# A change to a kernel

A Trainium2 kernel in raw Bass for eight cores. Each change is traced through the code before it is run; then its result is given, and at the end why.

## The inputs

From the reference program:

~~~python
D_MODEL = 1024
BATCH = 8
SEQ = 2048
DEPTH = 1
CHUNK = 64
HEAD_DIM = 64
D_FF = 2816
EPS = 1e-6
NEG_INF = -1e30
H_A = 8
KV_A = 2
G_A = H_A // KV_A
WINDOW_A = 128
BACK_A = WINDOW_A // CHUNK
H_B = 8
BACK_B = 8
REL_CLIP = 128
N_REL = 2 * REL_CLIP + 1
QA = H_A * HEAD_DIM
KVA = KV_A * HEAD_DIM
QB = H_B * HEAD_DIM
D_IN = QA + 2 * KVA + 3 * QB
SPLITS = (QA, QA + KVA, QA + 2 * KVA, QA + 2 * KVA + QB, QA + 2 * KVA + 2 * QB)
D_MIX = QA + QB
N_MOD = 9
kernel_name = "hybrid_chunk_causal_swa_sink_relbias_macaron"
def setup_inputs(seed: int = 0) -> dict:
    key = jax.random.key(seed)
    ks = jax.random.split(key, 32)
    f32 = jnp.float32
    def w(k, shape, fan_in, mult=1.0):
        return jax.random.normal(k, shape, f32) * (mult * fan_in ** -0.5)
    def gain(k, n):
        return 1.0 + 0.05 * jax.random.normal(k, (DEPTH, n), f32)
    def bias(k, n):
        return 0.02 * jax.random.normal(k, (DEPTH, n), f32)
    return {
        "x": jax.random.normal(ks[0], (BATCH, SEQ, D_MODEL), f32),
        "c": jax.random.normal(ks[1], (BATCH, D_MODEL), f32),
        "w_ada": w(ks[2], (DEPTH, D_MODEL, N_MOD * D_MODEL), D_MODEL, 0.3),
        "b_ada": bias(ks[3], N_MOD * D_MODEL),
        "g_pre_ffn1": gain(ks[4], D_MODEL),
        "w_gate1": w(ks[5], (DEPTH, D_MODEL, D_FF), D_MODEL),
        "w_up1": w(ks[6], (DEPTH, D_MODEL, D_FF), D_MODEL),
        "w_down1": w(ks[7], (DEPTH, D_FF, D_MODEL), D_FF),
        "g_post_ffn1": gain(ks[8], D_MODEL),
        "g_pre_mix": gain(ks[9], D_MODEL),
        "w_in": w(ks[10], (DEPTH, D_MODEL, D_IN), D_MODEL),
        "b_in": bias(ks[11], D_IN),
        "sinks_a": jax.random.normal(ks[12], (DEPTH, H_A), f32),
        "rel_bias_b": 0.5 * jax.random.normal(ks[13], (DEPTH, H_B, N_REL), f32),
        "g_grp_a": gain(ks[14], QA),
        "g_grp_b": gain(ks[15], QB),
        "w_out": w(ks[16], (DEPTH, D_MIX, D_MODEL), D_MIX),
        "b_out": bias(ks[17], D_MODEL),
        "g_post_mix": gain(ks[18], D_MODEL),
        "g_pre_ffn2": gain(ks[19], D_MODEL),
        "w_gate2": w(ks[20], (DEPTH, D_MODEL, D_FF), D_MODEL),
        "w_up2": w(ks[21], (DEPTH, D_MODEL, D_FF), D_MODEL),
        "w_down2": w(ks[22], (DEPTH, D_FF, D_MODEL), D_FF),
        "g_post_ffn2": gain(ks[23], D_MODEL),
    }
~~~

## The kernel

This version passes the check below. Parts that the changes do not touch are left out, as marked.

~~~python
import numpy as np
from contextlib import ExitStack
import concourse.bass as bass
import concourse.mybir as mybir
from concourse.bass_utils import run_bass_kernel_spmd
F32 = mybir.dt.float32
BF16 = mybir.dt.bfloat16
AF = mybir.ActivationFunctionType
ALU = mybir.AluOpType
D = 1024
SEQ = 2048
DFF = 2816
NJ = DFF // 128
TPH = 8
NSLOT = 3
NFIRST = 7
# ... lines 17 to 22 stand in the diff
        self.cnt = {}
        self.last_w = {}
        self.readers = {}
# ... lines 26 to 31 stand in the diff
        if cur:
            self.reg_prev[region] = dict(cur)
            self.reg_cur[region] = {}
    def _need(self, eng, ev, needs):
        key, val = ev
        if self.known[eng].get(key, 0) >= val:
# ... lines 38 to 44 stand in the diff
            ev = self.last_w.get(r)
            if ev is not None:
                if eng == 'pe' and ev[0] == own:
                    continue
                self._need(eng, ev, needs)
        strict = eng != 'pe'
        for w in writes:
            ev = self.last_w.get(w)
# ... lines 53 to 84 left out
    idx = []
# ... lines 86 to 91 left out
    return np.array(idx, dtype=np.int64)
# ... lines 93 to 100 left out
    for ko, koff in enumerate((-1, 0)):
# ... lines 102 to 114 left out
def build_nc(stage=3, dbg=False):
    nc = bass.Bass("TRN2", target_bir_lowering=False)
    def din(name, shape, dt=F32):
        return nc.dram_tensor(name, list(shape), dt, kind="ExternalInput")
# ... lines 119 to 140 left out
    def sb(name, shape, dt):
        return es.enter_context(nc.sbuf_tensor(name, list(shape), dt))
    X = sb("X", [128, TPH, D], F32)
    HT = sb("HT", [128, 8, 1024], BF16)
    R1 = sb("R1", [128, 11264], F32)
    R2 = sb("R2", [128, 11264], F32)
# ... lines 147 to 151 left out
    GG = sb("GG", [128, 1024], F32)
# ... lines 153 to 155 left out
    XH = sb("XH", [128, 2, 1024], F32)
# ... lines 157 to 170 left out
    ST = sb("ST", [128, 128], F32)
    BHL = sb("BHL", [128, 1664], BF16)
    ONES = sb("ONES", [128, 128], BF16)
    PSALL = es.enter_context(nc.psum_tensor("psall", [128, 8, 512], F32))
# ... lines 175 to 193 left out
    QAT = R2b[:, 0:4096].rearrange("p (g t) -> p g t", t=1024)
    QBT = R2b[:, 4096:8192].rearrange("p (g t) -> p g t", t=1024)
    KBT = R2b[:, 8192:12288].rearrange("p (g t) -> p g t", t=1024)
    KAT = R2b[:, 12288:13312]
    VA = R2b[:, 13312:14352].rearrange("p (t e) -> p t e", e=130)
    VB = R2b[:, 14352:18512].rearrange("p (t e) -> p t e", e=520)
    NPT = 6
# ... lines 201 to 203 left out
    S = Sched()
# ... lines 205 to 212 left out
    ring_state = {'issued': 0, 'cycle': 0}
# ... lines 214 to 234 left out
    def ring_keys(i):
        assert ring_state['issued'] > i, (i, ring_state)
        return [("ring", ring_slot[i])] + slot_keys(ring_slot[i])
    def ring_release(i):
        ring_free[ring_slot[i]] = True
        ring_pump()
# ... lines 241 to 252 left out
    def plan_half(hf):
        plan = {}
        def add(tag, item, slot=None):
            plan[tag] = len(ring_items)
            ring_items.append(item)
            if slot is None:
                slot = ring_state['cycle']
                ring_state['cycle'] = (slot + 1) % NSLOT
            ring_slot.append(slot)
        def ada(i, hh, slot=None):
            add(("ada", i, hh), full(wada_d[2 * i + hh]), slot)
        for g in range(11):
            if hf == 0 and g in (8, 9):
                for n in ((0, 1) if g == 8 else (2, 3, 4, 5)):
                    ada(2 + n // 2, n % 2, 8 + n % 2)
            add(("gu", 0, g), full(wgu_d[0][g]), g if hf == 0 and 3 <= g < 8 else None)
# ... lines 269 to 275 stand in the diff
            add(("gu", 1, g), full(wgu_d[1][g]))
        for g in range(NFIRST):
            add(("gu", 1, g + 11), full(wgu_d[1][g]))
        if hf == 0:
            for n in range(4):
                r = (TPH + 2 * n) * 128
                add(("xp", n), xpair(x_d[r:r + 256, :].rearrange("(a p) d -> p a d", p=128)))
        return plan
    plans = [plan_half(0), plan_half(1)]
    def ps_key(i):
        return ("ps", i)
    def dma_sp(out, in_, writes, reads=(), ch=None, regions=()):
        S.op('sp', lambda e: e.dma_start(out=out, in_=in_), reads=reads, writes=writes,
             dma=ch, regions=regions)
    def x_load(t, r0, reads=()):
# ... lines 291 to 297 left out
        for n, (i, hh) in enumerate(((1, 0), (1, 1), (0, 0), (0, 1))):
# ... lines 299 to 337 left out
        for i, (dst, src, key) in enumerate(((MASK, maskB_d, ("qbp", 1)),
                                             (EB[:].rearrange("p a h q -> p (a h q)"), rbT_d, ("eb",)),
                                             (EA[:].rearrange("p a h q -> p (a h q)"), biasA_d, ("ea",)))):
# ... lines 341 to 347 left out
        bank = 7
        def fn(e):
            ins = None
            for cc in range(4):
                for k in range(8):
                    ins = e.matmul(PS[bank][:, cc:cc + 1], lhsT=lhs[:, k, cc * 128:(cc + 1) * 128],
                                   rhs=SC[:, k:k + 1], start=(k == 0), stop=(k == 7))
            return ins
# ... lines 356 to 361 left out
        idx = plans[0][("ada", i, hh)]
# ... lines 363 to 381 left out
    XBUF = [(XHB[:, 0, 0:1024], [("xh", 0)]), (XHB[:, 1, 0:1024], [("xh", 1)]),
            (YB[:], [("yb", 0), ("yb", 1)]), (SG1B, [("sg", 1)])]
    def rstd_act(c, c3):
        c2 = newst(1)
        S.op('act', lambda e: e.activation(out=ST[:, c2:c2 + 1], in_=ST[:, c:c + 1], func=AF.Sqrt, bias=EPSC[:, 0:1], scale=1.0),
             reads=[("st", c), ("epsc",)], writes=[("st", c2)])
        S.op('dve', lambda e: e.reciprocal(out=ST[:, c3:c3 + 1], in_=ST[:, c2:c2 + 1]),
             reads=[("st", c2)], writes=[("st", c3)])
    def rstd(c, c3, n=1):
# ... lines 391 to 397 stand in the diff
        front_scale(src, keys, xb, front_square(src, keys, root or rstd))
    def front_square(src, keys, root=rstd):
# ... lines 400 to 422 stand in the diff
        def fn(e):
            ins = None
            for k in range(8):
                bk, c0 = where(k)
# ... lines 427 to 433 stand in the diff
                     [("HT", t, k)], bk != bank)
    def start_block(s):
        for t in range(4):
            src, skeys = XBUF[t]
            front(X[:, t, :], [("X", t)], t, rstd_act)
            def fn(e, t=t, src=src):
                ins = None
                for k in range(8):
                    ins = e.transpose(out=PSB[:, k // 2, (k % 2) * 512 + t * 128:(k % 2) * 512 + (t + 1) * 128],
                                      in_=src[:, k * 128:(k + 1) * 128], identity=IDENTB[:])
                return ins
            S.op('pe', fn, reads=skeys + [("identb",)], writes=[ps_key(b) for b in range(4)])
    def start_block_evac(s):
        for k in range(8):
            mod_evac(s, k, HT[:, k, 0:512], PSB[:, k // 2, (k % 2) * 512:(k % 2) * 512 + 512], ps_key(k // 2),
# ... lines 449 to 471 stand in the diff
            if hf == 0:
                x_load(t, (TPH + t) * 128)
    def gu_order(n):
        o = [(g, jj, 0) for g in range(n) for jj in range(2)] + [(g, jj, 1) for g in range(n) for jj in range(2)]
        return o + [(g, jj, tb) for g in range(n, 11) for jj in range(2) for tb in range(2)]
# ... lines 477 to 479 left out
    def gu_phase(hf, f, order, hooks, after_g, wd_at):
        plan = plans[hf]
# ... lines 482 to 488 left out
        last = {}
        for i, (g, jj, tb) in enumerate(order):
            last[g] = i
        for i, (g, jj, tb) in enumerate(order):
# ... lines 493 to 501 left out
            def fn(e, rb=rb, jj=jj, tb=tb, bG=bG, bU=bU):
                ins = None
                for k in range(8):
                    e.matmul(PS[bG][:], lhsT=rb[:, k, jj * 128:(jj + 1) * 128],
                             rhs=HT[:, k, tb * 512:(tb + 1) * 512], start=(k == 0), stop=(k == 7))
                for k in range(8):
                    ins = e.matmul(PS[bU][:], lhsT=rb[:, k, 256 + jj * 128:256 + (jj + 1) * 128],
                                   rhs=HT[:, k, tb * 512:(tb + 1) * 512], start=(k == 0), stop=(k == 7))
                return ins
# ... lines 511 to 531 left out
                        def fn(e, t=t, hh=hh, bk=bk, g=g):
                            ins = None
                            for j in (2 * g, 2 * g + 1):
                                ins = e.matmul(PS[bk][:], lhsT=AT[:, t // 4, j, (t % 4) * 128:(t % 4 + 1) * 128],
                                               rhs=WD[:, j, hh * 512:(hh + 1) * 512], start=(j == 0), stop=(j == NJ - 1))
                            return ins
# ... lines 538 to 540 left out
                def fn(e, t=t, hh=hh, bk=bk):
                    ins = None
                    for j in range(NJ):
                        ins = e.matmul(PS[bk][:], lhsT=AT[:, t // 4, j, (t % 4) * 128:(t % 4 + 1) * 128],
                                       rhs=WD[:, j, hh * 512:(hh + 1) * 512], start=(j == 0), stop=(j == NJ - 1))
                    return ins
# ... lines 547 to 551 left out
    def mixer(hf):
        plan = plans[hf]
# ... lines 554 to 568 left out
        def proj_T(tag, g, dst3, gi, bcol, name, tb, bank):
            idx = plan[tag]
            slot = ring_slot[idx]
            def fn(e):
                ins = None
                for k in range(8):
                    ins = e.matmul(PS[bank][:], lhsT=RING[:, slot, k, g * 128:(g + 1) * 128],
# ... lines 576 to 582 stand in the diff
            idx = plan[tag]
            slot = ring_slot[idx]
            def fn(e):
                for k in range(8):
                    e.matmul(PS[bank][:], lhsT=HT[:, k, t * 128:(t + 1) * 128], rhs=RING[:, slot, k, 0:512],
# ... lines 588 to 594 stand in the diff
        def proj_VA(tag, t, bank):
            idx = plan[tag]
            slot = ring_slot[idx]
            def fn(e):
                for k in range(8):
                    e.matmul(PS[bank][:, 0:128], lhsT=HT[:, k, t * 128:(t + 1) * 128],
# ... lines 601 to 607 stand in the diff
        for v in (R2b[:, 18512:21584], QPX[:]):
            S.op('pool', (lambda e, v=v: e.memset(v, 0.0)), writes=[("qap", 0), ("qap", 1), ("qbp", 0), ("qbp", 1)],
                 regions=("R2",))
        S.op('pool', lambda e: e.memset(VA.rearrange("p t (h e) -> p t h e", e=65)[:, :, :, 64:65], 1.0),
             writes=[("vaones",)], regions=("R2",))
# ... lines 613 to 625 stand in the diff
                if tag == ("win", 1) and g == 2:
# ... lines 627 to 650 stand in the diff
                    ins = e.matmul(PS[bank][:], lhsT=RING[:, slot, k, part * 256 + jj * 128:part * 256 + (jj + 1) * 128],
# ... lines 652 to 658 stand in the diff
                S.op('dve', lambda e: e.scalar_tensor_tensor(out=SG[:, 1, :], in0=SG[:, 1, :], scalar=1.0, in1=PS[bank][:],
                                                             op0=ALU.add, op1=ALU.mult),
                     reads=[("sg", 1), ps_key(bank)], writes=[("sg", 1)])
            else:
                S.op('dve', lambda e: e.scalar_tensor_tensor(out=AT[:, 0, j, :], in0=SG[:, 1, :], scalar=0.5,
                                                             in1=PS[bank][:], op0=ALU.mult, op1=ALU.mult),
# ... lines 665 to 700 stand in the diff
            koA = [ko for ko in (-1, 0) if M + ko >= 0]
            koB = [ko for ko in (-4, -3, -2, -1, 0) if M + ko >= 0]
            lst = [("A", kv, ko) for kv in range(2) for ko in koA] + [("B", quad, ko) for ko in koB for quad in range(2)]
            for x, (kind, a, ko) in enumerate(lst):
                units.append((m, kind, a, ko, x, len(lst)))
        NU = len(units)
        SBANKS = (0, 1, 5)
        tyB = {0: 0, -1: 1, -2: 2, -3: 2, -4: 3}
        def kv_src(m, koff):
            mk = m + koff
            if mk >= 0:
                ka = KAT[:, mk * 128:(mk + 1) * 128]
                kb = lambda j: KBT[:, j, mk * 128:(mk + 1) * 128]
                kk = [("KAT", None, mk // 4)], [("KBT", j, mk // 4) for j in range(4)], [("VA", mk), ("vaones",)], [("VB", mk), ("vbones",)]
# ... lines 715 to 718 left out
            return ka, kb, VAP[:, pk, :], VBP[:, pk, :], [[("kvp", i)] for i in range(4)]
        def pads(m):
            qb_ = m % 2
            tl = slice(m * 128, (m + 1) * 128)
            qbv = QBP[qb_].rearrange("p (j r) q -> p j r q", r=2)
# ... lines 724 to 732 stand in the diff
            qb_ = m % 2
            sb_ = SBANKS[u % 3]
            pi = u % NPT
            if kind == "A":
                def fn(e):
                    e.matmul(PS[sb_][:], lhsT=IDENTB[:], rhs=EA[:, ko + 1, a * 4:(a + 1) * 4, :].rearrange("p h q -> p (h q)"),
                             start=True, stop=False)
                    return e.matmul(PS[sb_][:], lhsT=ka, rhs=QAP[qb_][:, a, :, :].rearrange("p g q -> p (g q)"),
                                    start=False, stop=True)
                rd = kk[0] + [("qap", qb_), ("ea",), ("identb",)]
            else:
                def fn(e):
                    ins = e.matmul(PS[sb_][:], lhsT=IDENTB[:],
                                   rhs=EB[:, tyB[ko], a * 4:(a + 1) * 4, :].rearrange("p h q -> p (h q)"),
                                   start=True, stop=False)
                    for jj in range(2):
                        j = a * 2 + jj
                        ins = e.matmul(PS[sb_][:, jj * 256:(jj + 1) * 256], lhsT=kb(j),
                                       rhs=QBP[qb_][:, 2 * j:2 * j + 2, :].rearrange("p h q -> p (h q)"),
# ... lines 752 to 758 stand in the diff
                pads(m + 1)
        started = set()
        def oslot(i, m):
            bank = 2 + i // 7
            first = (m, bank) not in started
            started.add((m, bank))
            return bank, (i % 7) * 65, first
        def pv_unit(u):
            m, kind, a, ko, x, n = units[u]
            ka, kb, va, vb, kk = kv_src(m, ko)
            pi = u % NPT
            slots = [oslot((8 if kind == "B" else 0) + 4 * a + i, m) for i in range(4)]
            def fn(e):
                ins = None
                for i in range(4):
                    bk, c, st_ = slots[i]
                    rhs = va[:, a * 65:(a + 1) * 65] if kind == "A" else vb[:, (4 * a + i) * 65:(4 * a + i + 1) * 65]
                    ins = e.matmul(PS[bk][:, c:c + 65], lhsT=PT[pi][:, i * 128:(i + 1) * 128], rhs=rhs, start=st_,
# ... lines 777 to 783 stand in the diff
            c = newst(16)
            stk = lambda c0, n: [("st", c0 + i) for i in range(n)]
            packs = ((2, 0, 7), (3, 7, 7), (4, 14, 2))
            for bk_, i0, nh in packs:
# ... lines 788 to 806 stand in the diff
            for grp in range(2):
# ... lines 808 to 814 stand in the diff
        def o_scale(m, v):
            yb = m % 2
            c5 = v["o"]
            for grp in range(2):
                S.op('dve', (lambda e, grp=grp: e.tensor_scalar(out=YB[:, grp * 512:(grp + 1) * 512],
# ... lines 820 to 840 stand in the diff
                def fn2(e, hh=hh):
                    for k in range(8):
                        e.matmul(PS[6 + hh][:], lhsT=HT[:, k, m * 128:(m + 1) * 128], rhs=WOUT[:, hh, k, :],
                                 start=(k == 0), stop=False)
# ... lines 845 to 977 stand in the diff
        load_gg(2)
        o = [(g, jj, 1) for g in range(NFIRST, NFIRST + 3) for jj in range(2)]
        o += [(10, jj, tb) for jj in range(2) for tb in range(2)]
        return o + [(g + 11, jj, 1) for g in range(NFIRST) for jj in range(2)]
    def save_kv():
        for i, (dst, src, keys) in enumerate((
                (KAP[:], KAT[:, 512:1024], [("KAT", None, 1)]),
                (KBP[:], KBT[:, :, 512:1024], [("KBT", j, 1) for j in range(4)]),
                (VAP[:], VA[:, 4:8, :], [("VA", t) for t in range(4, 8)] + [("vaones",)]),
                (VBP[:], VB[:, 4:8, :], [("VB", t) for t in range(4, 8)] + [("vbones",)]))):
            dma_sp(dst, src, [("kvp", i)], reads=keys, ch=("kv", i), regions=("R2",))
# ... lines 989 to 1044 left out
    for n, (i, hh) in enumerate(((1, 0), (1, 1), (0, 0), (0, 1))):
        ada_mm(ADAB[n][0], [("adab", n)] + ADAB[n][1], i, hh)
        if n == 1:
            make_gmod(0)
    ring_free[8] = ring_free[9] = True
    ring_pump()
    start_block_evac(0)
    first_tiles()
# ... lines 1053 to 1059 stand in the diff
        rest = mixer(hf)
        gu_phase(hf, 1, rest, {}, {}, wd_late)
        down_final(hf)
        if hf == 0:
            load_gg(0)
    sem_keys = sorted(S.cnt.keys(), key=str)
# ... lines 1066 to 1068 left out
    def run_engine(e, name):
        for needs, fn, key, inc in S.ops[name]:
# ... lines 1071 to 1073 left out
            ins.then_inc(sems[key], inc)
# ... lines 1075 to 1107 left out
        idx = np.clip(q_ - s_ - koff * 128, -128, 128) + 128
# ... lines 1109 to 1149 left out
~~~

## The check

Each version is built for the chip and then run in the instruction-level simulator with its race detector on. The run must end, and the outputs must be finite and agree with the reference within bounds. A version can fail by a data race, a semaphore race, a deadlock, NaN or inf, wrong values, a read of memory that it has not written, or a refusal by the build. The simulator fills memory that was never written with NaN and refuses most reads of bytes that still belong to an earlier tile.

## Change 1, to the kernel above

~~~diff
--- before.py
+++ after.py
@@ -17,6 +17,8 @@
 EPS = 1e-6
 NEGM = -30000.0
 ENGS = ('pe', 'act', 'dve', 'pool', 'sp')
+EST = {'pe': 0.2, 'act': 0.62, 'dve': 0.68, 'pool': 0.6, 'sp': 0.1}
+LAT = 0.2
 class Sched:
     def __init__(self):
         self.ops = {e: [] for e in ENGS}
@@ -26,6 +28,40 @@
         self.known = {e: {} for e in ENGS}
         self.reg_prev = {}
         self.reg_cur = {}
+        self.restart()
+    def restart(self):
+        self.t = {e: 0.0 for e in ENGS}
+        self.tdma = 0.0
+        self.tw = {}
+        self.tr = {}
+    def avail(self, eng, reads, writes):
+        t = 0.0
+        for k in list(reads) + list(writes):
+            e, f = self.tw.get(k, (eng, 0.0))
+            t = max(t, f + (0.0 if e == eng else LAT))
+        for k in writes:
+            for e, f in self.tr.get(k, {}).items():
+                t = max(t, f + (0.0 if e == eng else LAT))
+        return t
+    def model(self, eng, reads, writes, dma, cost):
+        t0 = max(self.t[eng], self.avail(eng, reads, writes))
+        if dma is None:
+            end = t0 + (EST[eng] if cost is None else cost)
+            self.t[eng] = end
+        else:
+            self.t[eng] = t0 + 0.6
+            if eng == 'pool':
+                self.tdma = max(self.tdma, t0) + (6.0 if cost is None else cost)
+                end = self.tdma + 2.0
+            else:
+                end = t0 + 4.0
+            eng = 'dma'
+        for k in writes:
+            self.tw[k] = (eng, end)
+            self.tr[k] = {}
+        for k in reads:
+            d = self.tr.setdefault(k, {})
+            d[eng] = max(d.get(eng, 0.0), end)
     def phase(self, region):
         prev = self.reg_prev.setdefault(region, {})
         cur = self.reg_cur.setdefault(region, {})
@@ -38,7 +74,8 @@
             return
         if needs.get(key, 0) < val:
             needs[key] = val
-    def op(self, eng, fn, reads=(), writes=(), dma=None, regions=()):
+    def op(self, eng, fn, reads=(), writes=(), dma=None, regions=(), cost=None):
+        self.model(eng, reads, writes, dma, cost)
         needs = {}
         own = ('E', eng)
         for r in reads:
@@ -269,7 +306,7 @@
         if hf == 0:
             for n in range(8):
                 ada(5 + n // 2, n % 2)
-        for tag, i in ((("win", 3, 0), 3), (("win", 4, 0), 4), (("win", 0), 0), (("win", 1), 1), (("win", 2), 2),
+        for tag, i in ((("win", 4, 0), 4), (("win", 3, 0), 3), (("win", 0), 0), (("win", 1), 1), (("win", 2), 2),
                        (("win", 4, 1), 4), (("win", 3, 1), 3)):
             add(tag, part256(win4_d) if i == 4 else full(win_d[i]))
         for g in range(11):
@@ -391,7 +428,7 @@
         k0 = [("st", c + i) for i in range(n)]
         k1 = [("st", c3 + i) for i in range(n)]
         S.op('pool', lambda e: e.tensor_scalar(out=ST[:, c3:c3 + n], in0=ST[:, c:c + n], scalar1=EPS, scalar2=None, op0=ALU.add),
-             reads=k0, writes=k1)
+             reads=k0, writes=k1, cost=0.35)
         S.op('pool', lambda e: e.tensor_tensor(out=ST[:, c3:c3 + n], in0=ST[:, c3:c3 + n], in1=NHALF[:, 0:n], op=ALU.pow),
              reads=k1 + [("nhalf",)], writes=k1)
     def front(src, keys, xb, root=None):
@@ -400,23 +437,23 @@
         c = newst(1)
         c3 = newst(1)
         S.op('act', lambda e: e.activation(out=JNK[:], in_=src, func=AF.Square, scale=1.0 / 32, accum_out=ST[:, c:c + 1]),
-             reads=keys, writes=[("sg", 0), ("st", c)])
+             reads=keys, writes=[("sg", 0), ("st", c)], cost=1.25)
         root(c, c3)
         return c3
     def front_scale(src, keys, xb, c3):
         dst, dkeys = XBUF[xb]
         S.op('dve', lambda e: e.tensor_scalar(out=dst, in0=src, scalar1=ST[:, c3:c3 + 1], scalar2=None, op0=ALU.mult),
-             reads=keys + [("st", c3)], writes=dkeys)
+             reads=keys + [("st", c3)], writes=dkeys, cost=0.7)
     def mod_evac(s, k, dst, psrc, pkey, wkeys, on_act):
         rd = [pkey, ("gmod", s), ("modt", 3 * s, 0), ("modt", 3 * s, 1)]
         sh = MODT[:, 3 * s * 8 + k:3 * s * 8 + k + 1]
         if on_act:
             S.op('act', lambda e: e.activation(out=dst, in_=psrc, func=AF.Identity, bias=sh, scale=GMOD[:, s, k:k + 1]),
-                 reads=rd, writes=wkeys)
+                 reads=rd, writes=wkeys, cost=0.38)
         else:
             S.op('dve', lambda e: e.tensor_scalar(out=dst, in0=psrc, scalar1=GMOD[:, s, k:k + 1], scalar2=sh,
                                                   op0=ALU.mult, op1=ALU.add),
-                 reads=rd, writes=wkeys)
+                 reads=rd, writes=wkeys, cost=0.28)
     def back(s, t, xb, bank, split=True):
         src, skeys = XBUF[xb]
         where = lambda k: (bank + 1, (k - 4) * 128) if split and k >= 4 else (bank, k * 128)
@@ -427,7 +464,7 @@
                 ins = e.transpose(out=PSB[:, bk, c0:c0 + 128], in_=src[:, k * 128:(k + 1) * 128],
                                   identity=IDENTB[:])
             return ins
-        S.op('pe', fn, reads=skeys + [("identb",)], writes=[ps_key(bank)] + ([ps_key(bank + 1)] if split else []))
+        S.op('pe', fn, reads=skeys + [("identb",)], writes=[ps_key(bank)] + ([ps_key(bank + 1)] if split else []), cost=0.65)
         for k in range(8):
             bk, c0 = where(k)
             mod_evac(s, k, HT[:, k, t * 128:(t + 1) * 128], PSB[:, bk, c0:c0 + 128], ps_key(bk),
@@ -449,23 +486,28 @@
                      [("HT", t, k) for t in range(4)], (k // 2) % 2 == 1)
     def postnorm_residual(t, b0, b1, final, hf):
         assert b1 == b0 + 1
-        post_add(t, b0, b1, final, hf, post_square(b0, b1))
+        c3 = post_square(b0, b1)
+        post_gate(t, b0, b1)
+        post_add(t, final, hf, c3)
     def post_square(b0, b1):
         c = newst(1)
         c3 = newst(1)
         S.op('act', lambda e: e.activation(out=JNK.rearrange("p (a b) -> p a b", a=2), in_=PSALL[:, b0:b0 + 2, :],
                                            func=AF.Square, scale=1.0 / 32, accum_out=ST[:, c:c + 1]),
-             reads=[ps_key(b0), ps_key(b1)], writes=[("sg", 0), ("st", c)])
+             reads=[ps_key(b0), ps_key(b1)], writes=[("sg", 0), ("st", c)], cost=1.25)
         rstd(c, c3)
         return c3
-    def post_add(t, b0, b1, final, hf, c3):
+    def post_gate(t, b0, b1):
+        xb = t % 2
+        S.op('dve', lambda e: e.tensor_tensor(
+            out=XH[:, xb, :].rearrange("p (a b) -> p a b", a=2), in0=PSALL[:, b0:b0 + 2, :],
+            in1=GG[:].rearrange("p (a b) -> p a b", a=2), op=ALU.mult),
+            reads=[ps_key(b0), ps_key(b1), ("gg",)], writes=[("xh", xb)], cost=1.25)
+    def post_add(t, final, hf, c3):
         xb = t % 2
         S.op('dve', lambda e: e.scalar_tensor_tensor(
-            out=XH[:, xb, :].rearrange("p (a b) -> p a b", a=2), in0=PSALL[:, b0:b0 + 2, :], scalar=ST[:, c3:c3 + 1],
-            in1=GG[:].rearrange("p (a b) -> p a b", a=2), op0=ALU.mult, op1=ALU.mult),
-            reads=[ps_key(b0), ps_key(b1), ("st", c3), ("gg",)], writes=[("xh", xb)])
-        S.op('dve', lambda e: e.tensor_tensor(out=X[:, t, :], in0=X[:, t, :], in1=XH[:, xb, :], op=ALU.add),
-             reads=[("X", t), ("xh", xb)], writes=[("X", t)])
+            out=X[:, t, :], in0=XH[:, xb, :], scalar=ST[:, c3:c3 + 1], in1=X[:, t, :], op0=ALU.mult, op1=ALU.add),
+            reads=[("X", t), ("xh", xb), ("st", c3)], writes=[("X", t)], cost=1.25)
         if final:
             r0 = (hf * TPH + t) * 128
             dma_sp(out_d[r0:r0 + 128, :], X[:, t, :], writes=[], reads=[("X", t)], ch=("o", t))
@@ -576,7 +618,7 @@
                                    rhs=HT[:, k, tb * 512:(tb + 1) * 512], start=(k == 0), stop=(k == 7))
                 return ins
             S.op('pe', fn, reads=ring_keys(idx) + [("HT", tb * 4 + tt, k) for tt in range(4) for k in range(8)],
-                 writes=[ps_key(bank)])
+                 writes=[ps_key(bank)], cost=1.73)
             dst = dst3[:, gi, tb * 512:(tb + 1) * 512] if gi is not None else dst3[:, tb * 512:(tb + 1) * 512]
             evac_T(dst, bank, bcol, (name, gi, tb))
         def proj_V(tag, t, bank):
@@ -588,7 +630,7 @@
                              start=(k == 0), stop=False)
                 return e.matmul(PS[bank][:], lhsT=ONES[:, :], rhs=BHL[:, 0:512], start=False, stop=True)
             S.op('pe', fn, reads=ring_keys(idx) + [("HT", t, k) for k in range(8)] + [("ones",), ("bhi",), ("blo",)],
-                 writes=[ps_key(bank)])
+                 writes=[ps_key(bank)], cost=1.95)
             S.op('act', lambda e: e.copy(out=VB[:, t, :].rearrange("p (h e) -> p h e", e=65)[:, :, 0:64],
                                          in_=PS[bank][:].rearrange("p (h d) -> p h d", d=64)),
                  reads=[ps_key(bank)], writes=[("VB", t)], regions=("R2",))
@@ -601,7 +643,7 @@
                              rhs=RING[:, slot, k, 128:256], start=(k == 0), stop=False)
                 return e.matmul(PS[bank][:, 0:128], lhsT=ONES[:, :], rhs=BHL[:, 512:640], start=False, stop=True)
             S.op('pe', fn, reads=ring_keys(idx) + [("HT", t, k) for k in range(8)] + [("ones",), ("bhi",), ("blo",)],
-                 writes=[ps_key(bank)])
+                 writes=[ps_key(bank)], cost=0.6)
             S.op('dve', lambda e: e.tensor_copy(out=VA[:, t, :].rearrange("p (h e) -> p h e", e=65)[:, :, 0:64],
                                                 in_=PS[bank][:, 0:128].rearrange("p (h d) -> p h d", d=64)),
                  reads=[ps_key(bank)], writes=[("VA", t)], regions=("R2",))
@@ -613,13 +655,13 @@
         S.op('pool', lambda e: e.memset(VB.rearrange("p t (h e) -> p t h e", e=65)[:, :, :, 64:65], 1.0),
              writes=[("vbones",)], regions=("R2",))
         trio = ((("win", 0), QAT, 48, "QAT"), (("win", 1), QBT, 52, "QBT"), (("win", 2), KBT, 56, "KBT"))
-        for t in range(4):
-            proj_V(("win", 3, 0), t, t)
-        ring_release(plan[("win", 3, 0)])
         proj_T(("win", 4, 0), 0, KAT, None, 60, "KAT", 0, 0)
         for t in range(4):
             proj_VA(("win", 4, 0), t, 1 + t % 3)
         ring_release(plan[("win", 4, 0)])
+        for t in range(4):
+            proj_V(("win", 3, 0), t, t)
+        ring_release(plan[("win", 3, 0)])
         n = 0
         for tag, dst3, b0, name in trio:
             for g in range(4):
@@ -627,24 +669,15 @@
                     back(1, 7, 1, 4)
                 proj_T(tag, g, dst3, g, b0 + g, name, 0, n % 4)
                 n += 1
+        S.restart()
         for hh in range(2):
             S.op('pool', (lambda e, hh=hh: e.dma_start(out=WOUT[:, hh, :, :], in_=wout_d[hh])),
                  writes=[("wo", hh)], dma=("wo", hh), regions=("R1hi",))
-        gb = [1]
-        def nb():
-            gb[0] ^= 1
-            return 6 + gb[0]
-        late = []
-        def cb():
-            if not late:
-                return nb()
-            late.append(late.pop(0))
-            return late[-1]
-        def gu_chunk(g, jj, part):
+        cbanks = [6, 7]
+        def gu_chunk(g, jj, part, bank):
             idx = plan[("gu", 1, g)]
             slot = ring_slot[idx]
             j = g * 2 + jj
-            bank = cb()
             def fn(e):
                 ins = None
                 for k in range(8):
@@ -652,7 +685,7 @@
                                    rhs=HT[:, k, 0:512], start=(k == 0), stop=(k == 7))
                 return ins
             S.op('pe', fn, reads=ring_keys(idx) + [("HT", tt, k) for tt in range(4) for k in range(8)],
-                 writes=[ps_key(bank)])
+                 writes=[ps_key(bank)], cost=1.73)
             if part == 0:
                 S.op('act', lambda e: e.activation(out=SG[:, 1, :], in_=PS[bank][:], func=AF.Tanh, scale=0.5),
                      reads=[ps_key(bank)], writes=[("sg", 1)])
@@ -665,36 +698,28 @@
                      reads=[("sg", 1), ps_key(bank)], writes=[("AT", j, 0)], regions=("R1lo",))
                 if jj == 1 and g < NFIRST:
                     ring_release(idx)
+        def ht_keys(ts):
+            return [("HT", t, k) for t in ts for k in range(8)]
         early = []
         for tag, dst3, b0, name in trio:
             for g in range(4):
-                early.append(lambda tag=tag, dst3=dst3, b0=b0, name=name, g=g:
-                             proj_T(tag, g, dst3, g, b0 + g, name, 1, nb()))
-            early.append((lambda tag=tag: ring_release(plan[tag]), None))
-        early.append(lambda: proj_T(("win", 4, 1), 0, KAT, None, 60, "KAT", 1, nb()))
+                early.append((plan[tag], ht_keys(range(4, 8)), lambda bank, tag=tag, dst3=dst3, b0=b0, name=name, g=g:
+                              proj_T(tag, g, dst3, g, b0 + g, name, 1, bank)))
+            early.append((None, None, lambda tag=tag: ring_release(plan[tag])))
+        early.append((plan[("win", 4, 1)], ht_keys(range(4, 8)),
+                      lambda bank: proj_T(("win", 4, 1), 0, KAT, None, 60, "KAT", 1, bank)))
         for t in range(4, TPH):
-            early.append(lambda t=t: proj_VA(("win", 4, 1), t, nb()))
-        early.append((lambda: ring_release(plan[("win", 4, 1)]), None))
-        early.append(lambda: proj_V(("win", 3, 1), 4, nb()))
-        mid = [(lambda t=t: proj_V(("win", 3, 1), t, nb())) for t in range(5, TPH)]
-        mid.append((lambda: ring_release(plan[("win", 3, 1)]), None))
-        gus = [(lambda: S.phase("R1lo"), None)]
+            early.append((plan[("win", 4, 1)], ht_keys([t]), lambda bank, t=t: proj_VA(("win", 4, 1), t, bank)))
+        early.append((None, None, lambda: ring_release(plan[("win", 4, 1)])))
+        early.append((plan[("win", 3, 1)], ht_keys([4]), lambda bank: proj_V(("win", 3, 1), 4, bank)))
+        mid = [(plan[("win", 3, 1)], ht_keys([t]), lambda bank, t=t: proj_V(("win", 3, 1), t, bank)) for t in range(5, TPH)]
+        mid.append((None, None, lambda: ring_release(plan[("win", 3, 1)])))
+        gus = [(None, None, lambda: S.phase("R1lo"))]
         for g in range(NFIRST + 3):
             for jj in range(2):
                 for part in range(2):
-                    gus.append(lambda g=g, jj=jj, part=part: gu_chunk(g, jj, part))
-        count = lambda lst: sum(1 for c in lst if not isinstance(c, tuple))
-        def run_chunks(lst, n):
-            done = 0
-            while lst:
-                if isinstance(lst[0], tuple):
-                    lst.pop(0)[0]()
-                    continue
-                if done >= n:
-                    return done
-                lst.pop(0)()
-                done += 1
-            return done
+                    gus.append((plan[("gu", 1, g)], ht_keys(range(4)),
+                                lambda bank, g=g, jj=jj, part=part: gu_chunk(g, jj, part, bank)))
         units = []
         for m in range(TPH):
             M = hf * TPH + m
@@ -724,9 +749,18 @@
             for r in range(2):
                 rows = slice(r * 64, r * 64 + 64)
                 S.op('dve', (lambda e, r=r, rows=rows: e.tensor_copy(out=QAP[qb_][rows, r, :, :], in_=QAT[rows, :, tl])),
-                     reads=[("QAT", g, m // 4) for g in range(4)], writes=[("qap", qb_)], regions=("R2",))
+                     reads=[("QAT", g, m // 4) for g in range(4)], writes=[("qap", qb_)], regions=("R2",), cost=0.27)
                 S.op('dve', (lambda e, r=r, rows=rows: e.tensor_copy(out=qbv[rows, :, r, :], in_=QBT[rows, :, tl])),
-                     reads=[("QBT", g, m // 4) for g in range(4)], writes=[("qbp", qb_)], regions=("R2",))
+                     reads=[("QBT", g, m // 4) for g in range(4)], writes=[("qbp", qb_)], regions=("R2",), cost=0.27)
+        def s_deps(u):
+            m, kind, a, ko, x, n = units[u]
+            kk = kv_src(m, ko)[4]
+            return kk[0 if kind == "A" else 1] + [("qap" if kind == "A" else "qbp", m % 2)], [ps_key(SBANKS[u % 3])]
+        def pv_deps(u):
+            m, kind, a, ko, x, n = units[u]
+            kk = kv_src(m, ko)[4]
+            h0 = (8 if kind == "B" else 0) + 4 * a
+            return kk[2 if kind == "A" else 3] + [("pt", u % NPT)], [ps_key(2 + i // 7) for i in (h0, h0 + 3)]
         def s_unit(u):
             m, kind, a, ko, x, n = units[u]
             ka, kb, va, vb, kk = kv_src(m, ko)
@@ -752,7 +786,7 @@
                                        start=False, stop=(jj == 1))
                     return ins
                 rd = kk[1] + [("qbp", qb_), ("eb",), ("identb",)]
-            S.op('pe', fn, reads=rd, writes=[ps_key(sb_)], regions=("R2",))
+            S.op('pe', fn, reads=rd, writes=[ps_key(sb_)], regions=("R2",), cost=0.45)
             S.op('act', lambda e: e.activation(out=PT[pi], in_=PS[sb_][:], func=AF.Exp, scale=0.125),
                  reads=[ps_key(sb_)], writes=[("pt", pi)], regions=("R1hi",))
             if x == n // 2 and m + 1 < TPH and m != 3:
@@ -777,7 +811,7 @@
                                    stop=False, skip_group_check=True)
                 return ins
             S.op('pe', fn, reads=[("pt", pi)] + kk[2 if kind == "A" else 3], writes=[ps_key(b) for b in sorted(set(s_[0] for s_ in slots))],
-                 regions=("R1hi", "R2"))
+                 regions=("R1hi", "R2"), cost=0.44)
             return x == n - 1
         def finalize(m):
             yb = m % 2
@@ -788,19 +822,19 @@
                 ov = PS[bk_][:, 0:nh * 65].rearrange("p (h e) -> p h e", e=65)
                 S.op('dve', (lambda e, ov=ov, i0=i0, nh=nh: e.tensor_copy(
                     out=ST[:, c + i0:c + i0 + nh], in_=ov[:, :, 64:65].rearrange("p h e -> p (h e)"))),
-                    reads=[ps_key(bk_)], writes=stk(c + i0, nh))
+                    reads=[ps_key(bk_)], writes=stk(c + i0, nh), cost=0.18)
             S.op('dve', lambda e: e.tensor_tensor(out=ST[:, c:c + 8], in0=ST[:, c:c + 8], in1=EXPS[:, 0:8], op=ALU.add),
-                 reads=stk(c, 8) + [("exps",)], writes=stk(c, 8))
+                 reads=stk(c, 8) + [("exps",)], writes=stk(c, 8), cost=0.18)
             c2 = newst(16)
             S.op('dve', lambda e: e.reciprocal(out=ST[:, c2:c2 + 16], in_=ST[:, c:c + 16]),
-                 reads=stk(c, 16), writes=stk(c2, 16))
+                 reads=stk(c, 16), writes=stk(c2, 16), cost=0.26)
             for bk_, i0, nh in packs:
                 ov = PS[bk_][:, 0:nh * 65].rearrange("p (h e) -> p h e", e=65)
                 dst = XH[:, yb, i0 * 64:(i0 + nh) * 64].rearrange("p (h d) -> p h d", d=64)
                 S.op('dve', (lambda e, ov=ov, dst=dst, i0=i0, nh=nh: e.tensor_tensor(
                     out=dst, in0=ov[:, :, 0:64],
                     in1=ST[:, c2 + i0:c2 + i0 + nh].unsqueeze(2).broadcast_to([128, nh, 64]), op=ALU.mult)),
-                    reads=[ps_key(bk_)] + stk(c2 + i0, nh), writes=[("xh", yb)])
+                    reads=[ps_key(bk_)] + stk(c2 + i0, nh), writes=[("xh", yb)], cost=0.68 if nh == 7 else 0.25)
         def o_norm(m, v):
             yb = m % 2
             c3 = newst(2)
@@ -808,7 +842,7 @@
                 S.op('act', (lambda e, grp=grp: e.activation(out=JNK[:, 0:512], in_=XH[:, yb, grp * 512:(grp + 1) * 512],
                                                              func=AF.Square, scale=512.0 ** -0.5,
                                                              accum_out=ST[:, c3 + grp:c3 + grp + 1])),
-                     reads=[("xh", yb)], writes=[("sg", 0), ("st", c3 + grp)])
+                     reads=[("xh", yb)], writes=[("sg", 0), ("st", c3 + grp)], cost=0.85)
             c5 = newst(2)
             rstd(c3, c5, 2)
             v["o"] = c5
@@ -820,21 +854,20 @@
                                                                 in0=XH[:, yb, grp * 512:(grp + 1) * 512],
                                                                 scalar1=ST[:, c5 + grp:c5 + grp + 1], scalar2=None,
                                                                 op0=ALU.mult)),
-                     reads=[("xh", yb), ("st", c5 + grp)], writes=[("yb", grp)])
-        def tail_a(m):
-            bank = nb()
+                     reads=[("xh", yb), ("st", c5 + grp)], writes=[("yb", grp)], cost=0.5)
+        def tail_a(m, bank):
             def fn(e):
                 ins = None
                 for k in range(8):
                     ins = e.transpose(out=PSB[:, bank, k * 128:(k + 1) * 128],
                                       in_=YB[:, k * 128:(k + 1) * 128], identity=IDENTB[:])
                 return ins
-            S.op('pe', fn, reads=[("yb", 0), ("yb", 1), ("identb",)], writes=[ps_key(bank)])
+            S.op('pe', fn, reads=[("yb", 0), ("yb", 1), ("identb",)], writes=[ps_key(bank)], cost=0.65)
             S.op('dve', lambda e: e.tensor_tensor(
                 out=HT[:, :, m * 128:(m + 1) * 128],
                 in0=PSB[:, bank, :].rearrange("p (k t) -> p k t", t=128),
                 in1=COLB[:, 61:69].unsqueeze(2).broadcast_to([128, 8, 128]), op=ALU.mult),
-                reads=[ps_key(bank), ("colb",)], writes=[("HT", m, kk) for kk in range(8)])
+                reads=[ps_key(bank), ("colb",)], writes=[("HT", m, kk) for kk in range(8)], cost=1.25)
         def tail_b(m):
             hold[0] = True
             for hh in range(2):
@@ -845,133 +878,140 @@
                     return e.matmul(PS[6 + hh][:], lhsT=ONES[:, :], rhs=BHL[:, 640 + hh * 512:640 + (hh + 1) * 512],
                                     start=False, stop=True)
                 S.op('pe', fn2, reads=[("wo", hh)] + [("HT", m, k) for k in range(8)] + [("ones",), ("bhi",), ("blo",)],
-                     writes=[ps_key(6 + hh)], regions=("R1hi",))
+                     writes=[ps_key(6 + hh)], regions=("R1hi",), cost=1.95)
         def back2(m):
-            gb[0] = 1
             back(2, m, m % 2, 6)
         chains = {}
         hold = [False]
-        vt = [0.0]
+        late = [False]
+        wdq = [0]
+        ready = set()
+        def first_free(banks):
+            return min(banks, key=lambda b: (S.avail('pe', [], [ps_key(b)]), cbanks.index(b)))
         def chain(m):
             v = {}
+            stk = lambda: [("st", v["o"] + i) for i in range(2)]
+            fx = [("X", m)]
+            xh = [("xh", m % 2)]
+            bb = [ps_key(6), ps_key(7)]
             def sq():
                 v["p"] = post_square(6, 7)
-            def post():
+            def gate():
+                post_gate(m, 6, 7)
                 hold[0] = False
-                post_add(m, 6, 7, False, hf, v["p"])
             def fsq():
-                v["f"] = front_square(X[:, m, :], [("X", m)])
-            steps = [(2.5, 0, False, lambda: o_norm(m, v)), (2.5, 0, False, lambda: o_scale(m, v)),
-                     (1.0, 0.6, True, lambda: tail_a(m)), (1.8, 3.9, True, lambda: tail_b(m)), (0.5, 0, False, sq),
-                     (2.5, 0, False, post), (3.0, 0, False, fsq),
-                     (2.5, 0, False, lambda: front_scale(X[:, m, :], [("X", m)], m % 2, v["f"])),
-                     (1.2, 0.6, True, lambda: back2(m))]
-            chains[m] = [steps, vt[0] + steps[0][0]]
+                v["f"] = front_square(X[:, m, :], fx)
+            chains[m] = [
+                ('act', lambda: (xh, [("sg", 0)]), lambda: o_norm(m, v)),
+                ('dve', lambda: (stk(), [("yb", 0), ("yb", 1)]), lambda: o_scale(m, v)),
+                ('pe', lambda: ([("yb", 0), ("yb", 1)], [ps_key(first_free((6, 7)))]), lambda: tail_a(m, first_free((6, 7)))),
+                ('pe', lambda: ([("HT", m, 0)], bb), lambda: tail_b(m)),
+                ('act', lambda: (bb, [("sg", 0)]), sq),
+                ('dve', lambda: (bb, xh), gate),
+                ('dve', lambda: ([("st", v["p"])] + xh, fx), lambda: post_add(m, False, hf, v["p"])),
+                ('act', lambda: (fx, [("sg", 0)]), fsq),
+                ('dve', lambda: ([("st", v["f"])], xh), lambda: front_scale(X[:, m, :], fx, m % 2, v["f"])),
+                ('pe', lambda: (xh, bb), lambda: back2(m))]
+        def can_run(m):
+            steps = chains[m]
+            if steps[0][0] == 'pe' and hold[0]:
+                return False
+            return m - 1 not in chains or len(chains[m - 1]) <= len(steps) - 2
         def run_step(m):
-            steps = chains[m][0]
-            dt, cost, bank, fn = steps.pop(0)
-            if bank:
-                assert not hold[0]
-            fn()
-            vt[0] += cost
-            if steps:
-                chains[m][1] = vt[0] + steps[0][0]
-            else:
+            chains[m].pop(0)[2]()
+            if not chains[m]:
                 del chains[m]
-                ready[m] = vt[0]
-        def can_run(m):
-            steps = chains[m][0]
-            if steps[0][2] and hold[0]:
-                return False
-            return m - 1 not in chains or len(chains[m - 1][0]) <= len(steps) - 2
-        def run_due(force=None):
+                ready.add(m)
+        def step_time(m):
+            eng, deps, fn = chains[m][0]
+            return S.avail(eng, *deps())
+        def run_due():
             for m in sorted(chains):
-                while m in chains and vt[0] >= chains[m][1] and can_run(m):
+                while m in chains and can_run(m) and chains[m][0][0] != 'pe':
+                    if step_time(m) > max(S.t[chains[m][0][0]], S.t['pe']) + 0.05:
+                        break
                     run_step(m)
-            if force is not None:
-                while any(m <= force for m in chains):
-                    todo = [m for m in sorted(chains) if can_run(m)]
-                    run_step(todo[0])
+        def source(u):
+            for lst, ok in ((early, True), (mid, True), (gus, 3 in ready)):
+                if not ok:
+                    return None
+                while lst and lst[0][0] is None:
+                    lst.pop(0)[2]()
+                if lst:
+                    return lst
+            return None
         def chunk(lst):
-            if hold[0] and not late:
-                return 0
-            n = run_chunks(lst, 1)
-            vt[0] += 1.72 * n
-            if late:
-                wdq[0] += n
+            idx, keys, fn = lst.pop(0)
+            fn(first_free(cbanks))
+            while lst and lst[0][0] is None:
+                lst.pop(0)[2]()
+            if late[0]:
+                wdq[0] += 1
                 if wdq[0] % 2 == 0 and wdq[0] <= 16:
                     wd_piece(1, wdq[0] // 2 - 1)
-            return n
-        wdq = [0]
-        ready = {}
+        def finish_until(mm):
+            while any(m <= mm for m in chains):
+                run_step([m for m in sorted(chains) if can_run(m)][0])
         pend = []
         first = {}
         for x, un in enumerate(units):
             first.setdefault(un[0], x)
-        n1 = count(early)
-        n2 = count(mid)
-        ngu = 4 * NFIRST - 4
-        done = [0, 0, 0]
-        boost = [0]
-        wd_done = [False]
         pads(0)
+        pads4 = False
         u = 0
-        gstart = None
         while u < NU or pend or chains:
+            run_due()
             m = units[u][0] if u < NU else TPH
-            if u < NU:
-                if m == 4 and u == first[4]:
-                    while early:
-                        if not chunk(early):
-                            vt[0] += 1.0
-                        run_due()
-                    pads(4)
-                if m == 5 and u == first[5]:
-                    while mid:
-                        if not chunk(mid):
-                            vt[0] += 1.0
-                        run_due()
-                s_unit(u)
-                pend.append(u)
-                vt[0] += 0.45
-            if m < 4:
-                while done[0] < n1 * (u + 1) / first[4] and chunk(early):
-                    done[0] += 1
-            elif m == 4:
-                while done[1] < n2 * (u + 1 - first[4]) / (first[5] - first[4]) and chunk(mid):
-                    done[1] += 1
-            elif 3 in ready:
-                if gstart is None:
-                    gstart = u
-                want = ngu * (u + 1 - gstart) / (NU - gstart) if u < NU else done[2] + 1
-                while done[2] < want and chunk(gus):
-                    done[2] += 1
-            keep = 0 if u >= NU else (5 if boost[0] > 0 else 3)
-            boost[0] -= 1
-            while len(pend) > keep:
-                w = pend.pop(0)
-                last = pv_unit(w)
-                vt[0] += 0.25
-                if last:
-                    mm = units[w][0]
-                    run_due(mm - 2)
-                    finalize(mm)
-                    chain(mm)
-                    boost[0] = 4
-                    break
-            if u >= NU and not pend and not wd_done[0]:
-                wd_done[0] = True
-                late.extend((0, 1, 5, 2, 3, 4))
+            if not pads4 and not early and u >= first[3]:
+                pads4 = True
+                pads(4)
+            if u >= NU and not pend and not late[0]:
+                late[0] = True
                 S.phase("R2")
-            if u == NU:
-                vt[0] += 0.3
-            run_due()
-            if hf == 0 and m == 5 and u == first[5]:
-                save_kv()
-            if u < NU:
+                cbanks[:] = [0, 1, 5, 2, 3, 4, 6, 7]
+            cand = []
+            for c in sorted(chains):
+                if can_run(c) and chains[c][0][0] == 'pe':
+                    cand.append((step_time(c), 0, lambda c=c: run_step(c)))
+            if pend:
+                def pv():
+                    w = pend.pop(0)
+                    if pv_unit(w):
+                        mm = units[w][0]
+                        finish_until(mm - 2)
+                        finalize(mm)
+                        chain(mm)
+                cand.append((S.avail('pe', *pv_deps(pend[0])), 1, pv))
+            blocked = (m == 4 and early) or (m == 5 and (early or mid))
+            if u < NU and len(pend) < NPT and not blocked:
+                def su():
+                    s_unit(u)
+                    pend.append(u)
+                cand.append((S.avail('pe', *s_deps(u)), 2, su))
+            lst = source(u)
+            if lst and late[0] and hold[0]:
+                cbanks[:] = [b for b in cbanks if b < 6]
+            elif late[0]:
+                cbanks[:] = [0, 1, 5, 2, 3, 4]
+            if lst and (late[0] or not hold[0]) and ring_state['issued'] > lst[0][0]:
+                t = S.avail('pe', ring_keys(lst[0][0]) + lst[0][1], [ps_key(first_free(cbanks))])
+                few = lst is gus and len(gus) <= 16 and u < NU
+                cand.append((t + (0.8 if few else 0.0), 3, lambda: chunk(lst)))
+            if not cand:
+                todo = [c for c in sorted(chains) if can_run(c)]
+                run_step(min(todo, key=step_time))
+                continue
+            now = S.t['pe'] + 0.1
+            go = min(cand, key=lambda c: (max(c[0], now), c[1]))
+            go[2]()
+            if go[1] == 2:
                 u += 1
-        while chunk(gus):
-            pass
+                if hf == 0 and u < NU and units[u][0] == 5 and u == first[5]:
+                    save_kv()
+        lst = source(u)
+        while lst:
+            chunk(lst)
+            lst = source(u)
         for q in range(wdq[0] // 2, 8):
             wd_piece(1, q)
         S.phase("R1hi")
@@ -1053,7 +1093,7 @@
     for hf in range(2):
         if hf == 0:
             gu_phase(0, 0, gu_order(7), hooks_first(), {10: [load_tables]},
-                     {6: [10], 7: [0, 1, 2], 8: [3, 4, 5, 6], 9: [7, 8, 9]})
+                     {5: [10, 0], 6: [1, 2, 3], 7: [4, 5, 6, 7], 8: [8, 9]})
         else:
             gu_phase(1, 0, gu_order(2), {1: [lambda: back(0, 7, 3, 6)]}, {}, wd_plain)
         down_mix(hf)
~~~

### Trace

1. The diff, hunk by hunk.
 - `EST`, `LAT`, `restart`, `avail`, `model`: a host-side time estimate inside `Sched`, with no chip memory. `op` gains `cost` and calls `self.model(...)`.
 - Ring plan: `("win", 4, 0)` now precedes `("win", 3, 0)`. In `mixer`, `proj_T`/`proj_VA` on `("win", 4, 0)` now precede the four `proj_V` on `("win", 3, 0)`.
 - `cost=` on `rstd`, `front_*`, `mod_evac`, `back`, the projections, pads, S and PV units, `finalize`, `o_norm`, `o_scale`.
 - `post_add` splits into `post_gate` (PSUM banks b0, b1 times `GG` into `XH`) and `post_add` (`XH` times `ST` plus `X`).
 - `nb`, `cb` and the list `late` go. `cbanks = [6, 7]`, `first_free` and an explicit `bank` argument replace them.
 - `early`, `mid`, `gus` become triples (ring index, keys, function).
 - The chain steps become (engine, deps, function), and a greedy issue loop replaces the paced one.
 - The `wd_at` table of the first phase moves pieces one to two groups earlier.

2. `op` and `model`. `self.restart()` runs inside `__init__`, so `self.t`, `tw` and `tr` exist before the first `op`. Does `model` touch the waits? It writes only `t`, `tdma`, `tw` and `tr`; `needs` still comes from `last_w`, `readers`, `reg_prev` and `known`. In `avail`, `self.tw.get(k, (eng, 0.0))` unpacks as the pair that `model` stores. The estimate can change only the order of issue. Closed.

3. Ring order. The first consumption in `mixer` is `proj_T(("win", 4, 0), ...)`, then four `proj_VA`, `ring_release`, then four `proj_V` and a release. The plan lists 4, 3, 0, 1, 2, 4, 3 in the same order. `early` runs tags 0, 1, 2, then `("win", 4, 1)`, then `("win", 3, 1)`, again as planned. Closed.

4. `proj_T` on bank 0 is followed by `proj_VA` on `1 + t % 3`: 1, 2, 3, 1. Then `proj_V` takes banks 0, 1, 2, 3. Every use writes `ps_key(bank)` and every evacuation reads it. Each group begins with `start=(k == 0)`. Closed.

5. `post_gate`: VectorE `tensor_tensor` with one PSUM input and one SBUF input, fp32 out into `XH`. The Trainium skill's PSUM page allows at most one tensor input of a VectorE instruction from PSUM, and `GG` is in SBUF. `post_add` reads `XH`, `ST[:, c3:c3+1]` and `X`, and writes `X` over exactly its own input. The keys `("xh", xb)`, `("st", c3)` and `("X", t)` are declared. (P·g)·r + x equals the former sum up to rounding. `postnorm_residual` keeps its signature. Whether a left-out line calls `post_add` directly with the old arguments is not visible. Closed on the printed callers.

6. `wd_at`. The order `gu_order(7)` ends groups 0 to 6 in the tb=1 pass, then runs 7 to 10. Groups 3 to 7 sit in slots 3 to 7. The new table puts pieces 10, 0 after g=5, 1 to 3 after g=6, 4 to 7 after g=7, and 8, 9 after g=8. The map from slot to bytes and the keys of `wd_piece` are left out, so the aliasing cannot be completed. Each of those groups has its last matmul issued before its trigger. No fault shown.

7. The loop before the tail. Initially `cbanks` is `[6, 7]`. `first_free((6, 7))` evaluates `cbanks.index(6)` = 0 and `cbanks.index(7)` = 1, so `tail_a` gets a bank. For a middle trip, m=3 with chain 2 alive: `tail_b` sets `hold[0] = True`, so `lst and (late[0] or not hold[0])` stops chunks from taking 6 and 7, and `can_run` stops PE chain steps. `gate` clears it after reading both banks. The PV accumulation in banks 2, 3, 4 is issued first in, first out from `pend`, and `finalize(mm)` follows the last PV of a block at once, before the next block's `start`. `finish_until(mm - 2)` frees `XH[mm % 2]` first. Closed.

8. Blocked units. At m=4 with `early` left, `blocked` holds S units back until `early` empties. `pads(4)` runs once `early` is empty and `u >= first[3]`; the pads hook in `s_unit` skips m=3, and `pads4` is tested at the head of each trip, before the S candidate of m=4. `pads(4)` writes qap 0 and qbp 0, last read by S units of m=2, already issued. Closed.

9. The tail. The last unit `NU-1` is issued as an S unit, making u = NU, and stays in `pend`. Its PV pops it, returns `x == n - 1` true, runs `finalize(7)` and `chain(7)`, and leaves `pend` empty. On the next trip `run_due()` runs only steps whose engine is not `'pe'`, of chain 7 at most `o_norm` and `o_scale`. Then `u >= NU and not pend and not late[0]` holds: `late[0] = True` and `cbanks[:] = [0, 1, 5, 2, 3, 4, 6, 7]`. So `tail_a(7)` has certainly not run when `late` is set.

10. Further down that same trip:
 `if lst and late[0] and hold[0]: cbanks[:] = [b for b in cbanks if b < 6]`
 `elif late[0]: cbanks[:] = [0, 1, 5, 2, 3, 4]`.
 Both arms drop 6 and 7. With `lst` empty the `elif` still runs. With `hold` true the filter keeps 0, 1, 5, 2, 3, 4. Every later trip repeats this, and the eight-bank list is assigned only once. From here on `cbanks` holds neither 6 nor 7.

11. Does anything ask for the position of 6 after that? The third step of chain 7 is
 `('pe', lambda: ([...], [ps_key(first_free((6, 7)))]), lambda: tail_a(m, first_free((6, 7))))`, and
 `first_free` is `min(banks, key=lambda b: (S.avail(...), cbanks.index(b)))`.
 `min` calls the key for 6 at once, and the tuple is built in full, so `cbanks.index(6)` is evaluated even where the times differ. On `[0, 1, 5, 2, 3, 4]` that raises `ValueError`.

12. Could `tail_a(7)` escape it? If it is a candidate on the trip that sets `late`, its `step_time` is taken while the list still has eight entries and succeeds. Its function is called by `go[2]()` after the reassignment, so it calls `first_free` on six entries and raises. If something else is picked, the next trip's `step_time(7)` raises when `tail_a` heads the chain. If `not cand`, `run_step(min(todo, key=step_time))` reaches the same call. The `while ... or chains` condition keeps looping until chain 7 is done, so the call cannot be skipped. This is in `mixer(0)`, on every build.

13. Remaining places. `chunk` calls `first_free(cbanks)` over members only, which is sound. The final `while lst` drain also uses members only. `few` merely biases a time. These do not matter once the generator stops.

14. Weighing. The PSUM gate split, the ring swap and the tracked keys close on their printed lines; the earlier WD pieces stay open only for left-out lines. The one certain fault is `first_free((6, 7))` after `cbanks` has lost 6 and 7. It depends on no engine timing and strikes while the instruction lists are being generated, before any simulation. The forecast is that the build stops with an exception at the last query tile's `tail_a` in the first half, so no kernel is produced.

Verdict before the run: the build refuses it (chance of passing: 3 in 100).

### Result

The version was refused by the build.

~~~text
ValueError: 6 is not in list
  line 927, in step_time: return S.avail(eng, *deps())
  line 907, in <lambda>: ('pe', lambda: ([("yb", 0), ("yb", 1)], [ps_key(first_free((6, 7)))]), lambda: tail_a(m, first_free((6, 7)))),
  line 890, in first_free: return min(banks, key=lambda b: (S.avail('pe', [], [ps_key(b)]), cbanks.index(b)))
  line 890, in <lambda>: return min(banks, key=lambda b: (S.avail('pe', [], [ps_key(b)]), cbanks.index(b)))
~~~

## Trying a fix

Steps 11 and 12 found it: the message's 6 is the bank that `cbanks.index(b)` misses, raised through `step_time` and the third step's lambda. `min` already keeps the first of equals, so the index can go. Separately, `save_kv()` must follow the emptying of `mid`.

~~~diff
--- before.py
+++ after.py
@@ -888,5 +888,5 @@
         ready = set()
         def first_free(banks):
-            return min(banks, key=lambda b: (S.avail('pe', [], [ps_key(b)]), cbanks.index(b)))
+            return min(banks, key=lambda b: S.avail('pe', [], [ps_key(b)]))
         def chain(m):
             v = {}
@@ -1006,7 +1006,7 @@
             go[2]()
             if go[1] == 2:
+                if hf == 0 and u == first[5]:
+                    save_kv()
                 u += 1
-                if hf == 0 and u < NU and units[u][0] == 5 and u == first[5]:
-                    save_kv()
         lst = source(u)
         while lst:
~~~

Every caller lists banks in the tie order, so the choice is unchanged and no lookup can raise. The old `save_kv()` place could precede `proj_V` for tiles 5 to 7; now the first S unit of m=5, which `blocked` holds until `early` and `mid` are empty, comes first. Remaining risk: the second half and the simulation were never reached, and left-out callers or `wd_piece` keys could hide another fault. A pass is likelier than not. Chance of passing: 82 in 100.

The patched version failed with a data race.

~~~text
PsumBankConflict: PSUM bank conflict (core 0): DVE READ(psall) and the earlier Activation READ(psall) both use PSUM bank 0, partitions 0-31, and nothing orders them: the earlier instruction is Activation instruction #83 and engine DVE is only synchronized with Activation instructions through #82. Two engines may not access one 2048-byte PSUM bank within the same 32-partition quadrant at the same time, reads included and whether or not their bytes overlap (here partitions 0-127 on Activation and 0-127 on DVE): the bank is one single-ported RAM per partition and the hardware does not arbitrate. On trn2 the NEFF runs to completion and NRT reports TRAINIUM_NC_ERROR_TYPE_PSUM_COLLISION (NRT_EXEC_COMPLETED_WITH_ERR, code 1004), a colliding read can return corrupted data and a colliding Activation or DVE write is mostly dropped; measured for every pairing of a PE write, an Activation read or write and a DVE read or write in one block, clean across quadrants and across banks. Order the two with a semaphore wait, or put them on different banks. (neuron-cc's scheduler fences such pairs, in a p
~~~

### A second try, on top of the first

The build fault is gone; it had hidden a PSUM conflict. DVE and Activation instruction #83 both read bank 0 across partitions 0-127, with DVE ordered only through #82. The likely pair, as the down phase's bank numbers are left out, is `post_square` and `post_gate`. Change 1 moved `("st", c3)` from the DVE instruction that reads PSUM to the one after it. That key had carried square, Pool root, DVE; `post_gate` now names only banks both engines merely read, `("gg",)` and `("xh", xb)`, and read after read makes no wait. The chain's `gate` on banks 6 and 7 has the same gap. A repair must make the gate wait for the square; a key written there and read in `post_gate` mends both callers without waiting for Pool.

~~~diff
--- before.py
+++ after.py
@@ -495,5 +495,5 @@
         S.op('act', lambda e: e.activation(out=JNK.rearrange("p (a b) -> p a b", a=2), in_=PSALL[:, b0:b0 + 2, :],
                                            func=AF.Square, scale=1.0 / 32, accum_out=ST[:, c:c + 1]),
-             reads=[ps_key(b0), ps_key(b1)], writes=[("sg", 0), ("st", c)], cost=1.25)
+             reads=[ps_key(b0), ps_key(b1)], writes=[("sg", 0), ("st", c), ("psq", b0)], cost=1.25)
         rstd(c, c3)
         return c3
@@ -503,5 +503,5 @@
             out=XH[:, xb, :].rearrange("p (a b) -> p a b", a=2), in0=PSALL[:, b0:b0 + 2, :],
             in1=GG[:].rearrange("p (a b) -> p a b", a=2), op=ALU.mult),
-            reads=[ps_key(b0), ps_key(b1), ("gg",)], writes=[("xh", xb)], cost=1.25)
+            reads=[ps_key(b0), ps_key(b1), ("gg",), ("psq", b0)], writes=[("xh", xb)], cost=1.25)
     def post_add(t, final, hf, c3):
         xb = t % 2
~~~

The gate now has a read-after-write need on the square's completion count, so both PSUM reads are ordered in the down phases and in the chains. No cycle arises: the square never waits for its own gate. The tracker is assumed to accept a fresh key, as it does for other names. Remaining risk lies in parts the simulation had not reached, namely the greedy mixer and the earlier down-weight pieces; the printed keys suggest they hold. Chance of passing: 84 in 100.

The patched version passed the check.

The pass bears out that the missing order lay between square and gate; the second try's placing in the down phase was a guess at left-out lines. The down matmuls read what the earlier down-weight pieces load, so by that placing the simulation had already reached those pieces, against the second try's list. Its "must" is also too strict: a square that waited for the gate would keep the two reads apart as well. The patch cures both faults, giving up overlap of the gate with its own square but not with the Pool root. The move of `save_kv()` was not tested alone, and nothing ran on a chip. The chain's deps `(bb, xh)` still omit the new key, so its time estimate ignores that wait.

## Why change 1 failed

Two rules decide it, the first the refusal and the second the race that the first patch uncovered. Python's `list.index` raises on an absent value; before the change `nb()` computed 6 or 7 and looked nothing up. And two engines may not access one PSUM bank in the same quadrant at once, reads included, as the Trainium skill's PSUM page states; the tracked keys order no read after a read. Before the change, the DVE read waited for the square through `("st", c3)`.

On a chip. The build refuses this version, so no program exists and nothing reaches a chip.

The trace in hindsight. Steps 9 to 12 decided the refusal. Step 12 is false in one branch: with `not cand`, every chain in `todo` has a step at its head that is not for `'pe'`, since a runnable `'pe'` step would be in `cand`; its other paths suffice. Step 2 overstates that the estimate "can change only the order of issue": through `first_free` it also picks the PSUM bank.

Step 5 counted PSUM inputs and declared keys, but did not ask what orders `post_gate` against the square that reads the same banks; its "Closed on the printed callers" is false. Step 14 repeats that in "the PSUM gate split" and is wrong to call the bank lookup "The one certain fault". Step 7's "Closed" passes over the same gap between the chain's `sq` and `gate` on banks 6 and 7.

No step looked at `save_kv()`, which the failing version calls as soon as `u == first[5]`, with nothing there that requires `mid` to be empty. The patched version calls it after the first S unit of m=5, which `blocked` holds back until then; no run shows whether the old place would have failed. Step 6 rested on left-out lines of `wd_piece`, and step 5 on unseen callers of `post_add`; the patched version keeps both parts of the change and passed.

To carry over. When a change lets a selector rank candidates by `list.index` in a list that is rebuilt during the loop, check that every fixed candidate still offered afterwards, up to the last queued step, is in the rebuilt list. When it drops an operand from an instruction that accesses PSUM, check whether that operand's wait was what kept another engine's access to the same bank and quadrant apart.
